# A change to a kernel

A Trainium2 kernel in Tile. Each change is traced through the code before it is run; then its result is given, and at the end why.

## The inputs

From the reference program:

~~~python
D_MODEL = 1024
BATCH = 1
SEQ = 256
DEPTH = 2
RET_HEADS = 4
RET_DK = 256
RET_DV = 512
RET_CHUNK = 128
MLA_HEADS = 8
MLA_NOPE = 128
MLA_ROPE = 64
MLA_V = 128
MLA_Q_RANK = 256
MLA_KV_RANK = 256
ATTN_Q_BLOCK = 128
MOBA_HEADS = 16
MOBA_DH = D_MODEL // MOBA_HEADS
MOBA_BLOCK = 256
MOBA_TOPK = 3
MOBA_Q_CHUNK = 32
ROPE_THETA = 10000.0
LN_EPS = 1e-5
RMS_EPS = 1e-6
NEG = -1e30
DN_ALPHA = (2.0 * DEPTH) ** 0.25
DN_BETA = (8.0 * DEPTH) ** -0.25
N_EVEN = (DEPTH + 1) // 2
N_ODD = DEPTH // 2
RET_W = RET_HEADS * RET_DV
MLA_W = MLA_HEADS * MLA_V
MOBA_W = MOBA_HEADS * MOBA_DH
EVEN_SPLITS = (RET_HEADS * RET_DK, RET_HEADS * RET_DK, RET_W, RET_W,
               MLA_Q_RANK, MLA_KV_RANK, MLA_ROPE, MLA_W)
EVEN_IN = sum(EVEN_SPLITS)
ODD_SPLITS = (MOBA_W, MOBA_W, MOBA_W, MOBA_W)
ODD_IN = sum(ODD_SPLITS)
kernel_name = "hybrid_retention_mla_moba_deepnorm"
_drawn_inputs = setup_inputs
def setup_inputs(seed: int = 0) -> dict:
    key = jax.random.key(seed)
    ks = jax.random.split(key, 16)
    f32 = jnp.float32
    nrm = lambda k, shape, fan_in, gain=1.0: jax.random.normal(k, shape, f32) * (gain * fan_in ** -0.5)
    x = jax.random.normal(ks[0], (BATCH, SEQ, D_MODEL), f32)
    offs = jax.random.randint(ks[1], (BATCH, 1), 0, 1024, dtype=jnp.int32)
    positions = (offs + jnp.arange(SEQ, dtype=jnp.int32)[None, :]).astype(jnp.int32)
    return {
        "x": x,
        "positions": positions,
        "w_in_even": nrm(ks[2], (N_EVEN, D_MODEL, EVEN_IN), D_MODEL),
        "q_norm_even": 1.0 + 0.02 * jax.random.normal(ks[3], (N_EVEN, MLA_Q_RANK), f32),
        "w_uq_even": nrm(ks[4], (N_EVEN, MLA_Q_RANK, MLA_HEADS * (MLA_NOPE + MLA_ROPE)), MLA_Q_RANK),
        "kv_norm_even": 1.0 + 0.02 * jax.random.normal(ks[5], (N_EVEN, MLA_KV_RANK), f32),
        "w_ukv_even": nrm(ks[6], (N_EVEN, MLA_KV_RANK, MLA_HEADS * (MLA_NOPE + MLA_V)), MLA_KV_RANK),
        "w_out_even": nrm(ks[7], (N_EVEN, RET_W + MLA_W, D_MODEL), RET_W + MLA_W, DN_BETA),
        "w_in_odd": nrm(ks[8], (N_ODD, D_MODEL, ODD_IN), D_MODEL),
        "w_out_odd": nrm(ks[9], (N_ODD, MOBA_W, D_MODEL), MOBA_W, DN_BETA),
        "ln_g": 1.0 + 0.02 * jax.random.normal(ks[10], (DEPTH, D_MODEL), f32),
        "ln_b": 0.02 * jax.random.normal(ks[11], (DEPTH, D_MODEL), f32),
    }
def setup_inputs(seed=0):
    import zlib
    import numpy as np
    out = dict(_drawn_inputs(seed))
    spreads = {}
    factors = {'q_norm_even': 8.0, 'w_uq_even': 2.955, 'kv_norm_even': 8.0}
    for name, (base, spread) in spreads.items():
        noise = np.random.default_rng([zlib.crc32(name.encode()), seed]).standard_normal(out[name].shape)
        drawn = base * np.exp(spread * noise) if base else spread * noise
        out[name] = __import__('jax').numpy.asarray(drawn.astype(out[name].dtype))
    for name, factor in factors.items():
        out[name] = (out[name] * factor).astype(out[name].dtype)
    return out
~~~

## The kernel

This version passes the check below.

~~~python
import math
from contextlib import ExitStack
import numpy as np
import concourse.bass as bass
import concourse.tile as tile
from concourse import mybir
from concourse._compat import with_exitstack
F32 = mybir.dt.float32
F32R = mybir.dt.float32r
BF16 = mybir.dt.bfloat16
I32 = mybir.dt.int32
AF = mybir.ActivationFunctionType
OP = mybir.AluOpType
AX = mybir.AxisListType
P = 128
S = 256
NT = S // P
DM = 1024
KD = DM // P
RH, RDK, RDV = 4, 256, 512
MH, MN, MR, MV = 8, 128, 64, 128
CH, CD = 16, 64
LN_EPS = 1e-5
RMS_EPS = 1e-6
ALPHA = 4.0 ** 0.25
THETA = 10000.0
MAGIC = 12582912.0
PI_HI = 3.1415925
WBUFS = 6
TAIL = 5
HOLD = 5
SCO = 6, 4, 5, 8
CPT = 3, 3, 4, 5
MRG = 1, 2, 2, 6
CSC = 3, 3, 3, 3
CAV = 4, 4, 4, 1
MSC = 2, 2, 2, 2
MPT = 5, 4, 3, 3
MAV = 3, 1, 3, 3
VAL = 1, 2, 1, 1
LAT1, LAT2, QR = 5, 2, 7
WARM = 8
BY_DVE = 1
CSK = 6
DECK = 7
OFF = np.cumsum([0, 1024, 1024, 2048, 2048, 256, 256, 64, 1024])
O_RQ, O_RK, O_RV, O_RG, O_MQ, O_MKV, O_MKR, O_MG = [int(v) for v in OFF[:8]]
def _r(a, n):
    return list(range(a, a + n))
def _plan():
    units = []
    def block(name, mat, cols, ks=_r(0, KD)):
        n = DM // len(cols)
        for i in range(0, len(ks), n):
            units.append((name, mat, ks[i:i + n], cols))
    mcols = _r(O_MQ, 256) + _r(O_MKR, 32), _r(O_MKV, 256) + _r(O_MKR + 32, 32)
    for k in range(KD):
        for cols in mcols if k == 0 else (mcols[0] + mcols[1],):
            units.append(("m", "in0", [k], cols))
    assert len(units) == KD + 1
    order = []
    for r in range(RH):
        order += _r(4 * r, 4) + _r(16 + 2 * r, 2) if r < RH - 1 else _r(16 + 2 * r, 2) + _r(4 * r, 4)
    def even_head(h, mid=None):
        ev = [h * RDK + 2 * i for i in range(RDK // 2)]
        od = [c + 1 for c in ev]
        block("qk", "in0", [O_RQ + c for c in ev + od] + [O_RK + c for c in ev + od])
        if mid:
            mid(h)
        block("v", "in0", _r(O_RV + h * RDV, RDV))
        block("g", "in0", _r(O_RG + h * RDV, RDV))
    def even_pair(h):
        block("mg", "in0", _r(O_MG + 256 * h, 256))
        w = MN + MR
        a, b = 2 * h * w, (2 * h + 1) * w
        units.append(("uq", "uq", [0, 1], _r(a, MN) + _r(b, MN)))
        w = MN + MV
        a, b = 2 * h * w, (2 * h + 1) * w
        units.append(("ukv", "ukv", [0, 1], _r(a, MN) + _r(b, MN) + _r(a + MN, MV) + _r(b + MN, MV)))
    even_head(0)
    units.append(("uqr", "uq", [0, 1], sum((_r(h * (MN + MR) + MN, MR) for h in range(MH)), [])))
    for h in range(RH):
        if h:
            even_head(h, even_pair if h == RH - 1 else None)
        if h == 2:
            for j in range(2):
                block("oa", "out0", _r(512 * j, 512), order[:12])
        if h < RH - 1:
            even_pair(h)
    block("ob", "out0", _r(0, DM), order[12:])
    for i in range(2):
        block("v", "in1", _r(2 * DM + 512 * i, 512))
    for i in range(4):
        for j, n in enumerate("qk"):
            c = j * DM + 256 * i
            block(n, "in1", sum((_r(c + CD * a + 32 * e, 32) for e in range(2) for a in range(4)), []))
        block("g", "in1", _r(3 * DM + 256 * i, 256))
    block("o1", "out1", _r(0, DM))
    return units, order
PLAN, OUT_ORDER = _plan()
CST = {}
DEC = []
def _consts():
    parts, n = [], 0
    def add(name, a):
        nonlocal n
        CST[name] = (n, n + a.shape[1])
        n += a.shape[1]
        parts.append(np.asarray(a, np.float32))
    i = np.arange(P)
    add("ident", np.eye(P))
    add("mask", np.concatenate([np.zeros((P, P)), np.where(i[None, :] <= i[:, None], 0.0, -1e30)], 1))
    inv_r = np.float32(1.0) / np.power(np.float32(THETA), np.linspace(0.0, 1.0, RDK // 2, dtype=np.float32))
    add("inv_r", inv_r.astype(np.float32)[:, None])
    d = np.arange(0, MR, 2, dtype=np.float32) / np.float32(MR)
    inv = np.float32(1.0) / np.power(np.float32(THETA), d)
    add("inv", np.broadcast_to(inv.astype(np.float32)[None, :], (P, MR // 2)))
    q = np.arange(S)
    for h in range(RH):
        rel = (q[None, :] - i[:, None]).astype(np.float64)
        lg = math.log(1.0 - 2.0 ** (-5.0 - h))
        DEC.append(np.where(rel >= 0, np.exp(lg * np.maximum(rel, 0.0)), 0.0) * RDK ** -0.5)
    for name, width in (("gq", 2), ("gkv", 2), ("posn", NT), ("pos", S)):
        CST[name] = (n, n + width)
        n += width
    return np.ascontiguousarray(np.concatenate(parts, 1)), n
CONSTS, NCST = _consts()
DECAY = np.ascontiguousarray(np.stack(DEC, 1), np.float32)
@with_exitstack
def trunk(ctx, tc, x, lng, lnb, w, cst, dec, out):
    nc = tc.nc
    cp = ctx.enter_context(tc.tile_pool(name="const", bufs=1))
    wp = ctx.enter_context(tc.tile_pool(name="weights", bufs=1))
    even = ctx.enter_context(ExitStack())
    wk = even.enter_context(tc.tile_pool(name="even", bufs=1))
    ps = ctx.enter_context(tc.tile_pool(name="psum", bufs=1, space=bass.MemoryType.PSUM))
    def pp(name):
        return ps.tile([P, 512], F32, name=name, tag="pp", bufs=4)
    def at(name):
        return ps.tile([P, 512], F32, name=name, tag="at", bufs=4)
    def mm3(o, a, b, ca, cb, start=False, stop=False):
        nc.tensor.matmul(o, ca(a[0]), cb(b[0]), start=start, stop=False, skip_group_check=True)
        nc.tensor.matmul(o, ca(a[1]), cb(b[0]), start=False, stop=False, skip_group_check=True)
        state["mm"] = nc.tensor.matmul(o, ca(a[0]), cb(b[1]), start=False, stop=stop, skip_group_check=True)
    def split_to(hi, lo, src):
        done = nc.scalar.activation(hi, src, AF.Copy)
        nc.vector.tensor_tensor(lo, src, hi.bitcast(F32), op=OP.subtract)
        return done
    def split(src, shape, name, pool=None, tag=None, bufs=1):
        pool = pool or wk
        tag = tag or name
        hi = pool.tile(shape, F32R, name=name + "_h", tag=tag + "_h", bufs=bufs)
        lo = pool.tile(shape, F32R, name=name + "_l", tag=tag + "_l", bufs=bufs)
        split_to(hi, lo, src)
        return hi, lo
    state = {"u": 0, "off": 0, "tick": 0}
    def fetch(name, extra=0, home=None):
        tag, _, ks, cols = PLAN[state["u"]]
        assert tag == name, (tag, name)
        n = len(ks) * len(cols) + extra
        raw = wk.tile([P, n], F32, name="raw", tag=home) if home else wp.tile([P, n], F32, name="raw", tag="raw", bufs=4)
        nc.sync.dma_start(raw, bass.AP(tensor=w.tensor, offset=w.offset + state["off"], ap=[[n, P], [1, n]]))
        state["u"] += 1
        state["off"] += n * P
        return raw, n, ks, cols
    def load(name, tags=None, raw=None):
        raw, n, ks, cols = raw or fetch(name)
        return ks, [t.rearrange("p (k c) -> p k c", c=len(cols)) for t in wsplit(raw, n, tags)]
    def wsplit(raw, n, tags):
        if not tags:
            return split(raw, [P, n], "w", wp, "w", WBUFS)
        hi, lo = [wk.tile([P, n], F32R, name="w_" + t, tag=t) for t in tags]
        split_to(hi, lo, raw)
        return hi, lo
    todo = []
    def add(task, wait=1):
        todo.append([state["tick"] + wait, task])
    def tick():
        state["tick"] += 1
        for entry in list(todo):
            if entry[0] > state["tick"]:
                continue
            try:
                with tc.issue_after(state["mm"].ins):
                    wait = next(entry[1])
            except StopIteration:
                todo.remove(entry)
                continue
            entry[0] = state["tick"] + (wait or 1)
            if wait:
                return
    def until(ready):
        while not ready():
            tick()
    idle = wk.tile([P, 512], BF16, name="idle", tag="sd")
    nc.vector.memset(idle, 0.0)
    halfpi = cp.tile([P, 1], F32, name="halfpi")
    nc.vector.memset(halfpi, math.pi / 2)
    warm = cp.tile([P, 1], F32, name="warm")
    nc.scalar.activation(warm, halfpi, AF.Sin)
    mhalf = cp.tile([P, 2], F32, name="mhalf")
    nc.vector.memset(mhalf, -0.5)
    pidle = at("pidle")
    for _ in range(WARM):
        nc.tensor.matmul(pidle, idle[:, :P], idle, start=True, stop=True)
    xT_hi = cp.tile([P, KD, S], F32R, name="xT_hi")
    xT_lo = cp.tile([P, KD, S], F32R, name="xT_lo")
    def x_rows(k):
        return xT_hi[:, k, :], xT_lo[:, k, :]
    cs = cp.tile([P, NCST], F32, name="cs")
    decay = wk.tile([P, RH, S], F32, name="decay", tag="decay")
    def cc(name):
        a, b = CST[name]
        return cs[:, a:b]
    ident = cc("ident")
    mask = cc("mask")
    gqn, gkvn = cc("gq"), cc("gkv")
    posn_i, pos_i = cc("posn").bitcast(I32), cc("pos").bitcast(I32)
    pm = [[(pp, at)[j](f"pm{t}{j}") for j in range(2)] for t in range(NT)]
    xn = [cp.tile([P, DM], F32, name=f"xn{t}") for t in range(NT)]
    homes = [None] * 4 + [n + e for n in ("rqk", "mqk", "rv") for e in ("_h", "_l")]
    first = [fetch("m", 0 if i == 1 else S, homes[i]) for i in range(KD + 1)]
    def x_low(k, raw):
        nc.vector.tensor_tensor(xT_lo[:, k, :], raw[:, :S], xT_hi[:, k, :].bitcast(F32), op=OP.subtract)
    for i, (raw, n, ks, cols) in enumerate(first):
        k = ks[0]
        if i != 1:
            at_act = nc.scalar.activation(xT_hi[:, k, :], raw[:, :S], AF.Copy)
            if i >= BY_DVE:
                x_low(k, raw)
            for at_k, dst, src in ((2, cs[:, 3 * P:], cst[:, 3 * P:]), (CSK, cs[:, :3 * P], cst[:, :3 * P]),
                                   (DECK, decay, dec)):
                if k == at_k:
                    with tc.issue_after(at_act.ins):
                        nc.scalar.dma_start(dst, src)
        m = len(cols)
        if i < BY_DVE:
            hi, lo = [wp.tile([P, m], F32R, name="w_" + e, tag="w_" + e, bufs=WBUFS) for e in "hl"]
            wv = hi, lo
            wr = raw[:, n - m:]
            nc.vector.tensor_copy(hi, wr)
            if i != 1:
                x_low(k, raw)
            nc.vector.tensor_tensor(lo, wr, hi.bitcast(F32), op=OP.subtract)
        else:
            wv = wsplit(raw[:, n - m:], m, None)
        blocks = [(max(i2, int(i == 1)), i2, t) for i2 in range(m // 288) for t in range(NT)]
        xs = x_rows(k)
        for e, (a, b) in enumerate(((0, 0), (1, 0), (0, 1))):
            for j, i2, t in blocks:
                state["mm"] = nc.tensor.matmul(pm[t][j][:, :288], xs[a][:, t * P:(t + 1) * P],
                                               wv[b][:, i2 * 288:(i2 + 1) * 288], start=k == 0 and e == 0,
                                               stop=k == KD - 1 and e == 2, skip_group_check=True)
    H2 = MR // 2
    cosr = wk.tile([P, S], F32, name="cosr")
    sinr = wk.tile([P, 2, S], F32, name="sinr")
    cosn = cp.tile([P, NT, H2], F32, name="cosn")
    sinn = cp.tile([P, NT, 2, H2], F32, name="sinn")
    posn = cp.tile([P, NT], F32, name="posn")
    na = S + NT * H2
    ang = wk.tile([P, 2 * S], F32, name="ang", tag="rot_a")[:, :na]
    rounds = wk.tile([P, 2 * S], F32, name="rounds", tag="rot_b")[:, :na]
    nc.vector.tensor_copy(posn, posn_i)
    for t in range(NT):
        nc.vector.tensor_scalar(ang[:, S + t * H2:S + (t + 1) * H2], cc("inv"), posn[:, t:t + 1], None, op0=OP.mult)
    nc.vector.tensor_copy(ang[:, :S], pos_i)
    nc.vector.tensor_scalar(ang[:, :S], ang[:, :S], cc("inv_r"), None, op0=OP.mult)
    nc.vector.tensor_scalar(rounds, ang, 1.0 / (2 * math.pi), MAGIC, op0=OP.mult, op1=OP.add)
    nc.vector.tensor_scalar(rounds, rounds, -MAGIC, None, op0=OP.add)
    rest = 2 * math.pi
    parts = []
    for bits in (2.0 ** -2, 2.0 ** -5, 2.0 ** -15, 2.0 ** -22):
        c = math.floor(rest / bits) * bits
        parts.append(c)
        rest -= c
    parts.append(rest)
    for c in parts:
        nc.vector.scalar_tensor_tensor(ang, rounds, -c, ang, op0=OP.mult, op1=OP.add)
    nc.vector.tensor_scalar(ang, ang, -PI_HI, PI_HI, op0=OP.max, op1=OP.min)
    nc.vector.scalar_tensor_tensor(rounds, ang, -1.0, ang, op0=OP.mult, op1=OP.max)
    angn, absn = [z[:, S:].rearrange("p (t d) -> p t d", t=NT) for z in (ang, rounds)]
    for cos, sin, z, za in ((cosn, [sinn[:, :, i, :] for i in range(2)], angn, absn),
                            (cosr, [sinr[:, i, :] for i in range(2)], ang[:, :S], rounds[:, :S])):
        for i, d in enumerate(sin):
            nc.scalar.activation(d, z, AF.Sin, scale=(1.0, -1.0)[i])
        nc.scalar.activation(cos, za, AF.Sin, bias=halfpi, scale=-1.0)
    def rope(src, t, nt, nh, dst, tag=None):
        b = wk.tile([P, nt * nh * MR], F32, name="rope_b", tag=tag or f"rope_b{nt * nh}")
        def v(z, d):
            return z.rearrange("p (t n d) -> p t n d", t=nt, d=d)
        c4 = cosn[:, t:t + nt, None, :].to_broadcast([P, nt, 2 * nh, H2])
        nc.vector.tensor_tensor(v(dst, H2), v(src, H2), c4, op=OP.mult)
        s4 = sinn[:, t:t + nt, :, :].rearrange("p t a d -> p t (a d)")[:, :, None, :].to_broadcast([P, nt, nh, MR])
        nc.vector.tensor_tensor(v(b, MR), v(src, MR), s4, op=OP.mult)
        bv, dv = [z.rearrange("p (n a d) -> p n a d", a=2, d=H2) for z in (b, dst)]
        nc.vector.tensor_tensor(dv, dv, bv[:, :, ::-1, :], op=OP.add)
    def transposed(srcs, n, hi, lo):
        for d in range(0, n, 2):
            pt = at("pt")
            pv = pt.rearrange("p (k s) -> p k s", k=2)
            for t in range(NT):
                for k in range(2):
                    nc.tensor.transpose(pv[:, k, t * P:(t + 1) * P], srcs[t][:, (d + k) * P:(d + k + 1) * P], ident)
            split_to(hi[:, d:d + 2, :], lo[:, d:d + 2, :], pv)
    lat = []
    got_qpe = []
    def latents():
        for j, g in ((0, gqn), (1, gkvn)):
            r = wk.tile([P, NT], F32, name=f"rms{j}")
            for t in range(NT):
                junk = wk.tile([P, 256], F32, name="junk", tag="og")
                nc.scalar.activation(junk, pm[t][j][:, :256], AF.Square, accum_out=r[:, t:t + 1])
            nc.vector.tensor_scalar(r, r, 1.0 / 256, RMS_EPS, op0=OP.mult, op1=OP.add)
            rs = wk.tile([P, NT], F32, name=f"rrms{j}")
            nc.gpsimd.tensor_tensor(rs, r, mhalf, op=OP.pow)
            nt = wk.tile([P, NT, 256], F32, name="latn", tag="rT_h", bufs=2)
            latn = [nt[:, t, :] for t in range(NT)]
            for t in range(NT):
                nc.scalar.activation(latn[t], pm[t][j][:, :256], AF.Copy, scale=rs[:, t:t + 1])
            lat.append((latn, g))
        mks = []
        for t in range(NT):
            mk = wk.tile([P, MR], F32, name="mk", tag="mk", bufs=2)
            for j in range(2):
                nc.vector.tensor_copy(mk[:, j * H2:(j + 1) * H2], pm[t][j][:, 256:288])
            mks.append(mk)
        yield LAT1
        both = [wk.tile([P, 4, S], F32R, name="lat_" + e, tag="lat_" + e) for e in "hl"]
        for j in range(2):
            latn, g = lat[j]
            pt = at("pt")
            pv = pt.rearrange("p (k s) -> p k s", k=2)
            for t in range(NT):
                for k in range(2):
                    nc.tensor.transpose(pv[:, k, t * P:(t + 1) * P], latn[t][:, k * P:(k + 1) * P], ident)
            hi, lo = [z[:, 2 * j:2 * j + 2, :] for z in both]
            for k in range(2):
                nc.scalar.activation(hi[:, k, :], pv[:, k, :], AF.Copy, scale=g[:, k:k + 1])
                nc.vector.scalar_tensor_tensor(lo[:, k, :], pv[:, k, :], g[:, k:k + 1],
                                               hi[:, k, :].bitcast(F32), op0=OP.mult, op1=OP.subtract)
            lat[j] = (hi, lo)
        kds = []
        for t in range(NT):
            kd = wk.tile([P, 2, MR], F32, name="kd", tag="kd", bufs=2)
            rope(mks[t], t, 1, 1, kd[:, 0, :])
            nc.vector.tensor_copy(kd[:, 1, :], kd[:, 0, :])
            kds.append(kd)
        yield LAT2
        pk = at("pk")
        for t in range(NT):
            nc.tensor.transpose(pk[:, t * P:(t + 1) * P], kds[t].rearrange("p a d -> p (a d)"), ident)
        lat.append(split(pk[:, :S], [P, S], "kpe"))
        yield 1
    def block_proj(name, lhs, tiles, nk=KD):
        done = 0
        while done < nk:
            ks, wv = load(name)
            for i, k in enumerate(ks):
                for t in range(NT):
                    mm3(tiles[t], lhs(k), wv, lambda z: z[:, t * P:(t + 1) * P], lambda z: z[:, i, :],
                        start=done == 0, stop=done == nk - 1)
                done += 1
            tick()
    def blockT_proj(name, o):
        ov = o.rearrange("p (c s) -> p c s", c=2)
        for _ in range(2):
            ks, wv = load(name)
            for i, k in enumerate(ks):
                for c in range(2):
                    mm3(ov[:, c, :], wv, x_rows(k), lambda z: z[:, i, c * P:(c + 1) * P], lambda z: z,
                        start=k == 0 and c == 0, stop=k == KD - 1)
            tick()
    def gate(src, shape, name, bufs):
        s = wk.tile(shape, F32, name=name, tag=name, bufs=bufs)
        nc.scalar.activation(s, src, AF.Tanh, scale=0.5)
        nc.vector.scalar_tensor_tensor(s, s, 1.0, src, op0=OP.add, op1=OP.mult)
        return s
    def rstd_of(stats, eps, half):
        mv = wk.tile([P, 2], F32, name="mv", tag="mv", bufs=4)
        nc.vector.bn_aggr(mv, stats)
        r = wk.tile([P, 2], F32, name="rstd", tag="rstd", bufs=4)
        sc = 4.0 if half else 1.0
        nc.vector.tensor_scalar(r[:, 1:2], mv[:, 1:2], eps, sc, op0=OP.add, op1=OP.mult)
        nc.gpsimd.tensor_tensor(r[:, 0:1], r[:, 1:2], mhalf[:, :1], op=OP.pow)
        nc.vector.scalar_tensor_tensor(r[:, 1:2], mv[:, 0:1], -1.0, r[:, 0:1], op0=OP.mult, op1=OP.mult)
        return r
    catT = {}
    def retention(h, mid=None):
        pq, pkk = pp("pq"), pp("pkk")
        v4 = [z.rearrange("p (c s) -> p c s", c=2) for z in (pq, pkk)]
        for _ in range(KD // 2):
            ks, wv = load("qk")
            for i, k in enumerate(ks):
                for c in range(4):
                    mm3(v4[c // 2][:, c % 2, :], wv, x_rows(k), lambda z: z[:, i, c * P:(c + 1) * P],
                        lambda z: z, start=k == 0 and c % 2 == 0, stop=k == KD - 1)
            tick()
        qkT = []
        both = [wk.tile([P, 4, S], F32R, name="rqk_" + e, tag="rqk_" + e) for e in "hl"]
        for n, p in enumerate(v4):
            a = wk.tile([P, 2, S], F32, name="rot_a", tag="rot_a")
            b = wk.tile([P, 2, S], F32, name="rot_b", tag="rot_b")
            nc.vector.tensor_tensor(a, p, cosr[:, None, :].to_broadcast([P, 2, S]), op=OP.mult)
            nc.vector.tensor_tensor(b, p, sinr, op=OP.mult)
            nc.vector.tensor_tensor(a, a, b[:, ::-1, :], op=OP.add)
            qkT.append([z[:, 2 * n:2 * n + 2, :] for z in both])
            split_to(*qkT[n], a)
        qT, kT = qkT
        got = {}
        def scores():
            pst = at("pst")
            for c in range(2):
                mm3(pst[:, :S], kT, qT, lambda z: z[:, c, :P], lambda z: z[:, c, :], start=c == 0, stop=c == 1)
            for c in range(2):
                mm3(pst[:, S:S + P], kT, qT, lambda z: z[:, c, P:], lambda z: z[:, c, P:], stop=c == 1)
            sd = wk.tile([P, S + P], F32, name="sd", tag="sd")
            nc.vector.tensor_tensor(sd[:, :S], pst[:, :S], decay[:, h, :], op=OP.mult)
            nc.vector.tensor_tensor(sd[:, S:], pst[:, S:S + P], decay[:, h, :P], op=OP.mult)
            got["sT"] = split(sd, [P, S + P], "sT")
            yield 1
        def values():
            while "v" not in got or "sT" not in got:
                yield 0
            sT, v = got["sT"], got["v"]
            po = [at("po") for t in range(NT)]
            mm3(po[0], sT, v[0], lambda z: z[:, :P], lambda z: z, start=True, stop=True)
            mm3(po[1], sT, v[0], lambda z: z[:, P:S], lambda z: z, start=True)
            mm3(po[1], sT, v[1], lambda z: z[:, S:], lambda z: z, stop=True)
            got["o"] = []
            for t in range(NT):
                st = wk.tile([P, 6], F32, name="st", tag="st", bufs=2)
                nc.vector.bn_stats(st, po[t])
                r = rstd_of(st, LN_EPS, True)
                o = wk.tile([P, RDV], F32, name="ro", tag="ro", bufs=2)
                state["late"] = nc.scalar.activation(o, po[t], AF.Identity, scale=r[:, 0:1], bias=r[:, 1:2])
                got["o"].append(o)
            yield 1
        def merge():
            while "o" not in got:
                yield 0
            for t in range(NT):
                nc.vector.tensor_tensor(got["o"][t], got["o"][t], got["g"][t], op=OP.mult)
            yield MRG[h]
            hi = wk.tile([P, 4, S], F32R, name=f"rT{h}_h", tag="rT_h", bufs=2)
            lo = wk.tile([P, 4, S], F32R, name=f"rT{h}_l", tag="rT_l", bufs=2)
            transposed(got["o"], 4, hi, lo)
            for i in range(4):
                catT[4 * h + i] = (hi[:, i, :], lo[:, i, :])
            yield 1
        add(scores(), SCO[h])
        if mid:
            mid(h)
        pvv = [pp("pv") for t in range(NT)]
        block_proj("v", x_rows, pvv)
        vh = wk.tile([P, NT, RDV], F32R, name="rv_h", tag="rv_h")
        vl = wk.tile([P, NT, RDV], F32R, name="rv_l", tag="rv_l")
        for t in range(NT):
            split_to(vh[:, t, :], vl[:, t, :], pvv[t])
        got["v"] = [(vh[:, t, :], vl[:, t, :]) for t in range(NT)]
        add(values(), VAL[h])
        pg = [pp("pg") for t in range(NT)]
        block_proj("g", x_rows, pg)
        got["g"] = [gate(pg[t], [P, RDV], "rgate", 2) for t in range(NT)]
        add(merge())
    def softmax(sc, scale, tag, pb):
        nh = len(sc)
        prob = wk.tile([P, nh, 3 * P], F32, name="prob", tag="prob", bufs=pb)
        nm = wk.tile([P, 2, nh], F32, name=tag + "_m", tag=tag + "_m", bufs=3)
        sm = wk.tile([P, 2, nh], F32, name=tag + "_s", tag=tag + "_s", bufs=3)
        parts = ((0, P), (P, P + S))
        for j in range(nh):
            for i, (a, b) in enumerate(parts):
                neg = wk.tile([P, S], F32, name="neg", tag="neg", bufs=4)
                nc.vector.tensor_tensor_reduce(out=neg[:, :b - a], in0=sc[j][:, a:b], in1=mask[:, S - b + a:],
                                               scale=-scale, scalar=3e38, op0=OP.add, op1=OP.min,
                                               accum_out=nm[:, i, j:j + 1])
                nc.scalar.activation(prob[:, j, a:b], neg[:, :b - a], AF.Exp, bias=nm[:, i, j:j + 1], scale=-1.0,
                                     accum_out=sm[:, i, j:j + 1])
        rinv = wk.tile([P, 2, nh], F32, name=tag + "_i", tag=tag + "_i", bufs=3)
        nc.vector.tensor_scalar(sm, sm, 2.0, None, op0=OP.mult)
        nc.vector.reciprocal(rinv, sm)
        for j in range(nh):
            for i, (a, b) in enumerate(parts):
                nc.scalar.activation(prob[:, j, a:b], prob[:, j, a:b], AF.Copy, scale=rinv[:, i, j:j + 1])
        return prob
    def causal_scores(o, q, k):
        for t, a, n in ((0, 0, P), (1, P, S)):
            mm3(o[:, a:a + n], q, k, lambda y: y[:, t * P:(t + 1) * P], lambda y: y[:, :n], start=t == 0)
    def paired_scores(o, q, k, start):
        for t, c, n in ((0, 0, P), (1, P, S)):
            for i, (x, y) in enumerate(((0, 0), (1, 0), (0, 1))):
                for a in range(2):
                    rs = slice(a * MR, (a + 1) * MR)
                    nc.tensor.matmul(o[a][:, c:c + n], q[x][rs, t * P:(t + 1) * P], k[y][rs, :n],
                                     start=start and t == 0 and i == 0, stop=i == 2, skip_group_check=True)
    def prob_T(prob, j, tag, bufs):
        pt = at("ppt")
        for b in range(3):
            nc.tensor.transpose(pt[:, b * P:(b + 1) * P], prob[:, j, b * P:(b + 1) * P], ident)
        return split(pt[:, :3 * P], [P, 3 * P], tag, bufs=bufs)
    def av(o, pT, v, cols, start):
        mm3(o, v, pT, lambda z: z[:, 0, cols], lambda z: z[:, :S], start=start)
        mm3(o[:, P:], v, pT, lambda z: z[:, 1, cols], lambda z: z[:, S:], stop=True)
    def rotary_queries():
        _, wv = load("uqr")
        pr = [pp("pr") for t in range(NT)]
        for t in range(NT):
            for k in range(2):
                mm3(pr[t], lat[0], wv, lambda z: z[:, k, t * P:(t + 1) * P], lambda z: z[:, k, :],
                    start=k == 0, stop=k == 1)
        qr = []
        for t in range(NT):
            z = wk.tile([P, MH * MR], F32, name="qr", tag="ro", bufs=2)
            rope(pr[t], t, 1, MH, z, "rot_b")
            qr.append(z)
        hi, lo = [wk.tile([P, MH // 2, S], F32R, name="qpe_" + e) for e in "hl"]
        lat.append((hi, lo))
        def later():
            while 3 not in catT:
                yield 0
            transposed(qr, MH // 2, hi, lo)
            got_qpe.append(1)
            yield 1
        add(later(), QR)
        tick()
    def mla(p):
        qlat, kvlat, kpe, qpe = lat
        pg = pp("pmg")
        blockT_proj("mg", pg)
        sg = gate(pg, [P, 512], "mgate", 1)
        both = [wk.tile([P, 4, S], F32R, name="mqk_" + e, tag="mqk_" + e) for e in "hl"]
        def nope(wv, l, n):
            pn = pp("pn")
            pv = pn.rearrange("p (a s) -> p a s", a=2)
            for k in range(2):
                for a in range(2):
                    mm3(pv[:, a, :], wv, l, lambda z: z[:, k, a * P:(a + 1) * P], lambda z: z[:, k, :],
                        start=k == 0 and a == 0, stop=k == 1)
            hi, lo = [z[:, 2 * n:2 * n + 2, :] for z in both]
            split_to(hi, lo, pv)
            return hi, lo
        _, uq = load("uq")
        qn = nope(uq, qlat, 0)
        tick()
        _, ukv = load("ukv")
        kn = nope(ukv, kvlat, 1)
        pvv = pp("pvv")
        for t in range(NT):
            for k in range(2):
                mm3(pvv[:, t * 256:(t + 1) * 256], kvlat, ukv, lambda z: z[:, k, t * P:(t + 1) * P],
                    lambda z: z[:, k, 256:512], start=t == 0 and k == 0, stop=k == 1)
        v = split(pvv.rearrange("p (t c) -> p t c", t=NT), [P, NT, 256], "mv")
        tick()
        def attend():
            while not got_qpe:
                yield 0
            sc = [at("sc") for a in range(2)]
            for a in range(2):
                causal_scores(sc[a], [z[:, a, :] for z in qn], [z[:, a, :] for z in kn])
            paired_scores(sc, [z[:, p, :] for z in qpe], kpe, False)
            prob = softmax(sc, (MN + MR) ** -0.5, "msm", 1)
            yield MPT[p]
            pTs = [prob_T(prob, a, "pT", 2) for a in range(2)]
            yield MAV[p]
            po = at("pom")
            pov = po.rearrange("p (a s) -> p a s", a=2)
            for a in range(2):
                av(pov[:, a, :], pTs[a], v, slice(a * P, (a + 1) * P), start=a == 0)
            og = wk.tile([P, 2, S], F32, name="mog", tag="og")
            nc.vector.tensor_tensor(og, pov, sg.rearrange("p (a s) -> p a s", a=2), op=OP.mult)
            hi, lo = split(og, [P, 2, S], f"mT{p}", tag="mT", bufs=2)
            for i in range(2):
                catT[16 + 2 * p + i] = (hi[:, i, :], lo[:, i, :])
            yield 1
        add(attend(), MSC[p])
    def out_proj(name, ks, src, last, between, pieces, spare=(), nxt=""):
        acc = [[(a, b, (pp if a % 512 == 0 else at)("acc")) for a, b in pieces[t]] for t in range(NT)]
        def part(n, wv, t, cols=None):
            for a, b, o in [cols] if cols else acc[t]:
                mm3(o[:, :b - a], src[ks[n]], wv, lambda z: z[:, t * P:(t + 1) * P],
                    lambda z: z[:, 0, a:b], start=n == 0, stop=n == len(ks) - 1)
        n0 = len(ks) - last
        early = [load(name)[1] for _ in range(3)]
        for t in range(NT):
            for n in range(3):
                until(lambda: ks[n] in src)
                part(n, early[n], t)
                tick()
        for n in range(3, n0):
            _, wv = load(name)
            until(lambda: ks[n] in src)
            for t in range(NT):
                part(n, wv, t)
            tick()
        held = [load(name, spare[i] if i < len(spare) else None)[1] for i in range(last)]
        ahead = [(n, load(n)) for n in nxt]
        for cols in acc[0]:
            for n in range(last):
                until(lambda: ks[n0 + n] in src)
                part(n0 + n, held[n], 0, cols)
                tick()
        assert not todo
        turns = between(0, acc[0])
        for cols in acc[1]:
            for n in range(last):
                if turns and cols is acc[1][-1] and n >= last - 2:
                    turns.pop(0)()
                part(n0 + n, held[n], 1, cols)
        return ahead, between(1, acc[1])
    def layer_norm(y, acc, alpha, g, b, square, after):
        n = len(acc)
        parts = [slice(a, e) for a, e, _ in acc]
        r = wk.tile([P, 2], F32, name="lr", tag="lr", bufs=2)
        mv = wk.tile([P, 2], F32, name="lmv", tag="lmv", bufs=2)
        def total(j, sl, **kw):
            if "normed" in state:
                with tc.issue_after(state.pop("normed").ins):
                    return total(j, sl, **kw)
            nc.vector.scalar_tensor_tensor(y[:, sl], y[:, sl], alpha, acc[j][2][:, :sl.stop - sl.start],
                                           op0=OP.mult, op1=OP.add, **kw)
        if square:
            sm = wk.tile([P, n + 1], F32, name="lsm", tag="lst", bufs=2)
            for j, sl in enumerate(parts):
                total(j, sl, accum_out=sm[:, j:j + 1])
            nc.vector.tensor_tensor(sm[:, 0:1], sm[:, 0:1], sm[:, 1:2], op=OP.add)
            nc.vector.tensor_scalar(mv[:, 0:1], sm[:, 0:1], 1.0 / DM, None, op0=OP.mult)
            nc.vector.tensor_scalar(mv[:, 1:2], sm[:, 0:1], -1.0 / DM, None, op0=OP.mult)
            sq = wk.tile([P, DM], F32, name="lsq", tag="lsq")
            nc.scalar.activation(sq, y, AF.Square, bias=mv[:, 1:2], accum_out=sm[:, n:n + 1])
            nc.vector.tensor_scalar(r[:, 1:2], sm[:, n:n + 1], 1.0 / DM, LN_EPS, op0=OP.mult, op1=OP.add)
        else:
            st = wk.tile([P, n, 6], F32, name="lst", tag="lst", bufs=2)
            for j, sl in enumerate(parts):
                total(j, sl)
                nc.vector.bn_stats(st[:, j, :], y[:, sl])
            nc.vector.bn_aggr(mv, st)
            nc.vector.tensor_scalar(r[:, 1:2], mv[:, 1:2], LN_EPS, None, op0=OP.add)
        nc.gpsimd.tensor_tensor(r[:, 0:1], r[:, 1:2], mhalf[:, :1], op=OP.pow)
        for sl in parts[:2]:
            nc.vector.scalar_tensor_tensor(y[:, sl], y[:, sl], mv[:, 0:1], g[:, sl], op0=OP.subtract, op1=OP.mult)
        for j, sl in enumerate(parts):
            if j > 1:
                nc.vector.scalar_tensor_tensor(y[:, sl], y[:, sl], mv[:, 0:1], g[:, sl], op0=OP.subtract, op1=OP.mult)
            state["normed"] = nc.vector.scalar_tensor_tensor(y[:, sl], y[:, sl], r[:, 0:1], b[:, sl],
                                                             op0=OP.mult, op1=OP.add)
            if after:
                after(j, sl)
    def affine_rows(layer, tags):
        pair = []
        for src, tag in zip((lng, lnb), tags):
            tl = wk.tile([P, DM], F32, name=f"{tag}_ln{layer}", tag=tag)
            nc.scalar.dma_start(tl, bass.AP(tensor=src.tensor, offset=src.offset + layer * DM, ap=[[0, P], [1, DM]]))
            pair.append(tl)
        return pair
    add(latents())
    for h in range(RH):
        retention(h, mla if h == RH - 1 else None)
        if h == 2:
            with tc.issue_after(state["late"].ins):
                for t in range(NT):
                    nc.scalar.dma_start(xn[t], x[t * P:(t + 1) * P, :])
            for j in range(2):
                sl = slice(j * 512, (j + 1) * 512)
                pa = [pp("pa") for t in range(NT)]
                block_proj("oa", lambda k: catT[k], pa, 12)
                for t in range(NT):
                    nc.vector.scalar_tensor_tensor(xn[t][:, sl], xn[t][:, sl], ALPHA, pa[t],
                                                   op0=OP.mult, op1=OP.add)
        if h == 0:
            rotary_queries()
        if h < RH - 1:
            mla(h)
    rows = affine_rows(0, ("decay", "rv_h"))
    def after_even(t, acc):
        def turn(j):
            d = 4 * j
            pt = at("pt")
            pv = pt.rearrange("p (k s) -> p k s", k=4)
            for i in range(4):
                nc.tensor.transpose(pv[:, i, :], xn[t][:, (d + i) * P:(d + i + 1) * P], ident)
            sl = (slice(None), slice(d, d + 4), slice(t * P, (t + 1) * P))
            state["turned"] = split_to(xT_hi[sl], xT_lo[sl], pv)
        layer_norm(xn[t], acc, 1.0, *rows, False, None)
        return [lambda: turn(0), lambda: turn(1)]
    held, turns = out_proj("ob", OUT_ORDER[12:], catT, TAIL, after_even, [((0, 512), (512, 1024))] * 2,
             [[n + e for e in ("_h", "_l")] for n in ("rqk", "mqk", "lat", "qpe")], "v" * HOLD)
    even.close()
    wk = ctx.enter_context(tc.tile_pool(name="odd", bufs=1))
    rows = affine_rows(1, ("lng", "lnb"))
    oT = {}
    cost = wk.tile([P, S], F32, name="cost")
    sint = wk.tile([P, 2, S], F32, name="sint")
    four = wk.tile([P, 2, NT, 4, H2], F32, name="four")
    for e, z in enumerate((cosn, sinn[:, :, 0, :])):
        nc.vector.tensor_copy(four[:, e], z[:, :, None, :].to_broadcast([P, NT, 4, H2]))
    def tables():
        pt = at("pt")
        for e in range(2):
            for t in range(NT):
                nc.tensor.transpose(pt[:, e * S + t * P:e * S + (t + 1) * P],
                                    four[:, e, t].rearrange("p a d -> p (a d)"), ident)
        nc.scalar.activation(cost, pt[:, :S], AF.Copy)
        for i in range(2):
            nc.scalar.activation(sint[:, i, :], pt[:, S:], AF.Copy, scale=(1.0, -1.0)[i])
    def quad_scores(o, q, k):
        for t, c, n in ((0, 0, P), (1, P, S)):
            for i, (x, y) in enumerate(((0, 0), (1, 0), (0, 1))):
                for e in range(2):
                    for a in range(4):
                        rs = slice(a * 32, (a + 1) * 32)
                        nc.tensor.matmul(o[a][:, c:c + n], q[x][rs, e, t * P:(t + 1) * P], k[y][rs, e, :n],
                                         start=t == 0 and i == 0 and e == 0, stop=i == 2 and e == 1,
                                         skip_group_check=True)
    def attend_odd(q, qT, kT, v, got):
        st = {}
        def first():
            sc = [at("sc") for a in range(4)]
            quad_scores(sc, qT, kT)
            for d in range(2):
                st[d] = softmax(sc[2 * d:2 * d + 2], CD ** -0.5, "csm", 2)
        def second():
            for d in range(2):
                st[d] = [prob_T(st[d], a, "pT", 4) for a in range(2)]
        def third():
            for d in range(2):
                po = at("poc")
                pov = po.rearrange("p (a s) -> p a s", a=2)
                for a in range(2):
                    c = (q % 2) * S + d * P + a * CD
                    av(pov[:CD, a, :], st[d][a], v, slice(c, c + CD), start=a == 0)
                og = wk.tile([P, S], F32, name="cog", tag="og", bufs=2)
                for a in range(2):
                    rs = slice(a * CD, (a + 1) * CD)
                    nc.vector.tensor_tensor(og[rs, :], pov[:CD, a, :], got["g"][rs, d * S:(d + 1) * S], op=OP.mult)
                oT[2 * q + d] = split(og, [P, S], f"oT{2 * q + d}")
        first()
        yield CPT[q]
        second()
        yield CAV[q]
        while "g" not in got:
            yield 0
        third()
        yield 1
    vs = []
    for i in range(2):
        vs.append([pp("pvo") for t in range(NT)])
    def value_chunk(i, wv, ks, t):
        for j, k in enumerate(ks):
            mm3(vs[i][t], x_rows(k), wv, lambda z: z[:, t * P:(t + 1) * P], lambda z: z[:, j, :],
                start=k == 0, stop=k == KD - 1)
    for t in range(NT):
        for n, (_, (ks, wv)) in enumerate(held):
            if turns and n == len(held) - 1:
                turns.pop(0)()
                turns.pop(0)()
            value_chunk(n // 4, wv, ks, t)
    tables()
    values = []
    for n in range(len(held), 8):
        if "turned" in state:
            with tc.issue_after(state.pop("turned").ins):
                ks, wv = load("v")
        else:
            ks, wv = load("v")
        for t in range(NT):
            value_chunk(n // 4, wv, ks, t)
        tick()
    for i in range(2):
        hi, lo = [wk.tile([P, NT, 512], F32R, name=f"cv{i}_{e}") for e in "hl"]
        for t in range(NT):
            split_to(hi[:, t, :], lo[:, t, :], vs[i][t])
        values.append((hi, lo))
    def rotated(n):
        pj = pp("pj")
        blockT_proj(n, pj)
        pv = pj.rearrange("p (c s) -> p c s", c=2)
        a = wk.tile([P, 2, S], F32, name="rot_a", tag="rot_a")
        b = wk.tile([P, 2, S], F32, name="rot_b", tag="rot_b")
        nc.vector.tensor_tensor(a, pv, cost[:, None, :].to_broadcast([P, 2, S]), op=OP.mult)
        nc.vector.tensor_tensor(b, pv, sint, op=OP.mult)
        nc.vector.tensor_tensor(a, a, b[:, ::-1, :], op=OP.add)
        return split(a, [P, 2, S], f"c{n}", bufs=2)
    for q in range(4):
        got = {}
        qT, kT = rotated("q"), rotated("k")
        add(attend_odd(q, qT, kT, values[q // 2], got), CSC[q])
        pg = pp("pg")
        blockT_proj("g", pg)
        got["g"] = gate(pg, [P, 512], "cgate", 2)
    def after_odd(t, acc):
        def store(j, cols):
            (nc.sync, nc.scalar, nc.sync)[j].dma_start(out[t * P:(t + 1) * P, cols], xn[t][:, cols])
        if t == 0:
            state.pop("normed")
        layer_norm(xn[t], acc, ALPHA, *rows, t == 0, store)
    out_proj("o1", _r(0, 8), oT, TAIL, after_odd,
             (((0, 512), (512, 1024)), ((0, 512), (512, 768), (768, 1024))))
    assert state["u"] == len(PLAN)
def _pack(mats, xt):
    out = []
    for u, (name, m, ks, cols) in enumerate(PLAN):
        a = mats[m].reshape(-1, P, mats[m].shape[1])
        a = a[ks][:, :, cols].transpose(1, 0, 2).reshape(P, -1)
        if name == "m" and u != 1:
            a = np.concatenate([xt[ks[0]], a], 1)
        out.append(a.reshape(-1))
    return np.concatenate(out)
def kernel(x, positions, w_in_even, q_norm_even, w_uq_even, kv_norm_even, w_ukv_even,
           w_out_even, w_in_odd, w_out_odd, ln_g, ln_b):
    import concourse.bacc as bacc
    from concourse.bass_utils import run_bass_kernel_spmd
    A = np.asarray
    mats = {"in0": A(w_in_even)[0], "uq": A(w_uq_even)[0], "ukv": A(w_ukv_even)[0], "out0": A(w_out_even)[0],
            "in1": A(w_in_odd)[0], "out1": A(w_out_odd)[0]}
    xs = A(x)[0]
    pos = np.ascontiguousarray(A(positions)[0], np.int32).view(np.float32)
    arrays = {
        "x": np.ascontiguousarray(xs),
        "lng": np.ascontiguousarray(A(ln_g)),
        "lnb": np.ascontiguousarray(A(ln_b)),
        "w": _pack(mats, xs.T.reshape(KD, P, S)),
        "cst": np.concatenate([CONSTS, A(q_norm_even)[0].reshape(2, P).T, A(kv_norm_even)[0].reshape(2, P).T,
                               pos.reshape(NT, P).T, np.broadcast_to(pos, (P, S))], 1),
        "dec": DECAY,
    }
    nc = bacc.Bacc("TRN2", target_bir_lowering=False, num_devices=1)
    args = {}
    for n, a in arrays.items():
        args[n] = nc.dram_tensor(n, a.shape, mybir.dt.from_np(a.dtype), kind="ExternalInput").ap()
    args["out"] = nc.dram_tensor("out", (S, DM), F32, kind="ExternalOutput").ap()
    with tile.TileContext(nc, schedule_with_timeline_sim=True) as tc:
        with tc.manual_schedule(engines={mybir.EngineType.PE}):
            trunk(tc, **args)
    r = run_bass_kernel_spmd(nc, [arrays], core_ids=[0])
    return r.results[0]["out"].reshape(1, S, DM)
~~~

## The check

Each version is built for the chip and then run in the instruction-level simulator with its race detector on. The run must end, and the outputs must be finite and agree with the reference within bounds. A version can fail by a data race, a semaphore race, a deadlock, NaN or inf, wrong values, a read of memory that it has not written, or a refusal by the build. The simulator fills memory that was never written with NaN and refuses most reads of bytes that still belong to an earlier tile. Tile gives a tile its slot at its first write; tiles of one tag take their slots in the order in which the code first writes them, while other ready work may be reordered; a deadlock over slots is found when the kernel is built.

## Change 1, to the kernel above

~~~diff
--- before.py
+++ after.py
@@ -711,36 +711,56 @@
                         nc.tensor.matmul(o[a][:, c:c + n], q[x][rs, e, t * P:(t + 1) * P], k[y][rs, e, :n],
                                          start=t == 0 and i == 0 and e == 0, stop=i == 2 and e == 1,
                                          skip_group_check=True)
-    def attend_odd(q, qT, kT, v, got):
-        st = {}
-        def first():
-            sc = [at("sc") for a in range(4)]
-            quad_scores(sc, qT, kT)
+    def attend_odd(q, qT, kT, prev, own):
+        def products(o, pT, v, cols, start):
+            for c, pc, j, st, sp in ((slice(0, S), slice(0, S), 0, start, False), (slice(P, S), slice(S, S + P), 1, False, True)):
+                for i, (x, y) in enumerate(((0, 0), (1, 0), (0, 1))):
+                    state["mm"] = nc.tensor.matmul(o[:, c], v[x][:, j, cols], pT[y][:, pc], start=st and i == 0,
+                                                   stop=sp and i == 2, skip_group_check=True)
+                    yield
+        def block(turn, av):
             for d in range(2):
-                st[d] = softmax(sc[2 * d:2 * d + 2], CD ** -0.5, "csm", 2)
-        def second():
-            for d in range(2):
-                st[d] = [prob_T(st[d], a, "pT", 4) for a in range(2)]
-        def third():
-            for d in range(2):
-                po = at("poc")
-                pov = po.rearrange("p (a s) -> p a s", a=2)
+                if av:
+                    po = pp("poc")
+                    pov = po.rearrange("p (a s) -> p a s", a=2)
+                pts = []
                 for a in range(2):
-                    c = (q % 2) * S + d * P + a * CD
-                    av(pov[:CD, a, :], st[d][a], v, slice(c, c + CD), start=a == 0)
-                og = wk.tile([P, S], F32, name="cog", tag="og", bufs=2)
-                for a in range(2):
-                    rs = slice(a * CD, (a + 1) * CD)
-                    nc.vector.tensor_tensor(og[rs, :], pov[:CD, a, :], got["g"][rs, d * S:(d + 1) * S], op=OP.mult)
-                oT[2 * q + d] = split(og, [P, S], f"oT{2 * q + d}")
-        first()
+                    if av:
+                        c = (av["q"] % 2) * S + d * P + a * CD
+                        steps = products(pov[:CD, a, :], av["pT"][d][a], av["v"], slice(c, c + CD), a == 0)
+                    if turn:
+                        pt = at("ppt")
+                        for b in range(3):
+                            if av:
+                                next(steps)
+                            nc.tensor.transpose(pt[:, b * P:(b + 1) * P], turn["prob"][d][:, a, b * P:(b + 1) * P], ident)
+                        pts.append(split(pt[:, :3 * P], [P, 3 * P], "pT", bufs=8))
+                    if av:
+                        for _ in steps:
+                            pass
+                if turn:
+                    turn["pT"][d] = pts
+                if av:
+                    og = wk.tile([P, S], F32, name="cog", tag="og", bufs=2)
+                    for a in range(2):
+                        rs = slice(a * CD, (a + 1) * CD)
+                        nc.vector.tensor_tensor(og[rs, :], pov[:CD, a, :], av["g"][rs, d * S:(d + 1) * S], op=OP.mult)
+                    n = 2 * av["q"] + d
+                    oT[n] = split(og, [P, S], f"oT{n}")
+        sc = [at("sc") for a in range(4)]
+        quad_scores(sc, qT, kT)
+        own["prob"] = [softmax(sc[2 * d:2 * d + 2], CD ** -0.5, "csm", 2) for d in range(2)]
+        own["pT"] = {}
         yield CPT[q]
-        second()
+        while prev and "g" not in prev:
+            yield 0
+        block(own, prev)
         yield CAV[q]
-        while "g" not in got:
-            yield 0
-        third()
-        yield 1
+        if q == 3:
+            while "g" not in own:
+                yield 0
+            block(None, own)
+            yield 1
     vs = []
     for i in range(2):
         vs.append([pp("pvo") for t in range(NT)])
@@ -780,13 +800,13 @@
         nc.vector.tensor_tensor(b, pv, sint, op=OP.mult)
         nc.vector.tensor_tensor(a, a, b[:, ::-1, :], op=OP.add)
         return split(a, [P, 2, S], f"c{n}", bufs=2)
+    got = [dict(q=q, v=values[q // 2]) for q in range(4)]
     for q in range(4):
-        got = {}
         qT, kT = rotated("q"), rotated("k")
-        add(attend_odd(q, qT, kT, values[q // 2], got), CSC[q])
+        add(attend_odd(q, qT, kT, got[q - 1] if q else None, got[q]), CSC[q])
         pg = pp("pg")
         blockT_proj("g", pg)
-        got["g"] = gate(pg, [P, 512], "cgate", 2)
+        got[q]["g"] = gate(pg, [P, 512], "cgate", 3)
     def after_odd(t, acc):
         def store(j, cols):
             (nc.sync, nc.scalar, nc.sync)[j].dma_start(out[t * P:(t + 1) * P, cols], xn[t][:, cols])
~~~

### Trace

**Step 1. The diff, hunk by hunk.**
- Hunk 1a: `attend_odd` takes `prev, own`. New generator `products` emits the six matmuls of `av`, one per `next`.
- Hunk 1b: new `block(turn, av)` interleaves the transposes of one head group with the value products of the group before. `po` moves from `at("poc")` to `pp("poc")`. Tag `pT` goes from `bufs=4` to `bufs=8`.
- Hunk 1c: scores and softmax are inlined, `own["prob"]` is stored, and the products of group q run in the generator of q+1. Group 3 runs its own last.
- Hunk 2: four `got` dicts, and tag `cgate` goes from 2 to 3 buffers.

**Step 2. Do the six matmuls keep their meaning?**
`for i, (x, y) in enumerate(((0, 0), (1, 0), (0, 1)))` pairs v hi with pT hi, v lo with pT hi, and v hi with pT lo, as `mm3(o, v, pT, ...)` did. The first `c` covers columns 0:256 with `pT[:, 0:256]` and `j=0`. The second covers 128:256 with `pT[:, 256:384]` and `j=1`. These are the old `av` calls.

Could an interleaved transpose clear the `has_written` bits of the open sum? The Trainium skill's PSUM page says a first matmul clears the whole 2 KiB bank on the quadrants it writes. The transposes write `pt = at("ppt")`, a separate bank-sized tile, so the sum in `poc` survives. For `a=1` no start flag is given. The `a=0` start left the bits of columns 256:512 clear, so the first `a=1` product overwrites. Closed by `start=st and i == 0` with `a == 0`.

**Step 3. Are the generator counts right?**
With both `turn` and `av`, three `next(steps)` run in the `b` loop, then `for _ in steps` drains the other three. With `turn` None all six are drained. With `av` None no `steps` is touched, since each use is guarded. No StopIteration escapes, because 3 is less than 6.

**Step 4. SBUF space.**
Growth is 4·2·1536 = 12288 B for `pT` and 2048 B for `cgate`.
The odd pool afterwards, in bytes per partition:
- `lng`/`lnb` 8192, `cost`/`sint`/`four` 5120, `prob` 6144, `csm_*` 288, `neg` 4096
- `pT` 24576, `og` 2048, `oT*` 16384, `cv*` 16384, `rot_*` 4096
- `cq`/`ck` 16384, `cgate` 6144, `lr`/`lmv`/`lst` 256, `lsq` 4096

The sum is 114208. With const 28192 (padded to 32 B) and weights 65536 it is 207936, which is about 4,900 below about 212,800.

The even pool sits on the same base. Its sum is:
- `sd` 1536, `decay` 4096, `rT` 16384, `rqk`/`mqk`/`rv` 24576, `cosr`/`sinr` 3072, `rot` 4096, `og` 2048
- rms 128, `mk` 512, `lat` 8192, `kd` 1024, `rope_b1` 256, `kpe` 2048, `sT` 3072, small statistics 320
- `ro` 4096, `rgate` 4096, `prob` 3072, `msm` 288, `neg` 4096, `pT` 6144, `qpe` 8192, `mgate` 2048, `mv` 4096, `mT` 8192, layer-norm statistics 256

That is 115936, more than the new odd pool, and it fits. `even.close()` frees it first, so space holds.

**Step 5. The tick timetable.**
Let t be the tick count after `rotated("k")` of q=0. Each q costs six ticks.
- q=0: added for t+3. Scores at t+3, and `CPT[0]=3` gives the block at t+6 with `prev` None.
- q=1: added at t+6, scores at t+9, block at t+12 with `av=got[0]`. This writes `oT[0]`, `oT[1]`.
- q=2: added at t+12, scores at t+15, `CPT[2]=4` gives the block at t+19, inside the g projection of q=3. This writes `oT[2]`, `oT[3]`.
- q=3: added at t+18, due at t+21. The g projection of q=3 ends at t+20, so all of this generator runs inside `out_proj`.

**Step 6. Do `pT`, `prob` and gate slots suffice?**
At t+12 the four `pT` pairs of group 0 are live and four more are written: eight slots. At t+19 the pairs of group 2 take those of group 0, last read at t+12. `prob` has two slots. Group 1 writes at t+9 after the transposes at t+6, and the later groups follow suit. Gates 0, 1 and 2 fill three slots, and gate 3 takes that of gate 0, read at t+12. Nothing here is circular.

**Step 7. Does `pp` hold the `poc` tiles during the q loop?**
First-write order on `pp` around t+12 is q1, k1, g1, q2, k2, poc, poc, g2. The first `poc` needs the slot of k1 and the second that of g1; both have their readers traced earlier. g2 needs q2's slot, also read. At t+19 the order is poc, poc, g2, q3, k3, g3, poc, poc; the two new ones take g2's and q3's slots, whose readers do not depend on them. These two groups get through.

**Step 8. Does `pp` still have a slot for group 3, inside `out_proj`?**
The accumulators are `(pp if a % 512 == 0 else at)("acc")` over `((0, 512), (512, 1024))` and `((0, 512), (512, 768), (768, 1024))`. The starts 0 and 512 are `pp` for both t. Only 768 is `at`. That is four `pp` tiles for four slots.

With `TAIL = 5` and eight entries, `n0 = 3`. The early loop goes:
- t=0, n=0: `oT[0]` exists, `part` writes two `pp` accumulators. Tick t+21 emits the scores of group 3 and yields `CPT[3]=5`, so the next is t+26.
- t=0, n=1 and n=2: ticks t+22 and t+23.
- t=1, n=0: two more `pp` accumulators and one `at`. Now `pp` is full. Tick t+24 ends group 2's generator.
- t=1, n=1 and n=2: ticks t+25 and t+26. At t+26 `block(own, prev)` runs with `av=got[2]` and `po = pp("poc")`.

The first product of that `poc` needs a fifth `pp` slot. Can an accumulator be released first? Each is read only by `total` in `layer_norm`, called from `between(0, ...)` and `between(1, ...)`. Those come after the `held` loop with `until(lambda: ks[n0 + n] in src)` and `part(n0 + n, held[n], 0, cols)`, which multiplies `oT[3]` to `oT[7]`. `oT[4]` is the split of `og`, and `og` reads `pov` of this very `poc`. So `poc` waits for an accumulator's slot, and the accumulator waits for matmuls that read what `poc` produces.

**Step 9. Can reordering break the ring?**
The tensor queue is under `manual_schedule`, so its order is as written. Tiles of one tag also take their first writes in code order, so `poc` cannot overtake the four accumulators. The last `block(None, own)` asks for two more `pp` tiles with the same result. The removed form used `at("poc")`, where only the 768 piece was resident, so three slots kept moving.

**Step 10. Weighing.**
Matmul order, PSUM bits, SBUF space and the other tags hold. The ring over the four `pp` slots is certain on every schedule and arises when the program is built. The forecast is a slot deadlock: four `acc` tiles hold tag `pp` while the `poc` tiles of groups 2 and 3 wait for it.

Verdict before the run: it deadlocks (chance of passing: 3 in 100).

### Result

The version deadlocked.

~~~text
DeadlockException: Deadlock detected!
Tile poc_4836 (needed by I-4838, InstMatmult from kernel.py::718) is waiting for a slot of tag 'pp' of pool 'psum' (bufs=4); all of that tag's slots are held by acc_4672, acc_4673, acc_4674, acc_4675.
If the tiles on a line above must be live at the same time, raise bufs= for their tag or give some of them another tag.
  line 851, in kernel: with tile.TileContext(nc, schedule_with_timeline_sim=True) as tc:
~~~

## Trying a fix

Step 8 found this: `poc_4836` is the fifth `pp` tile, and `acc_4672` to `acc_4675` hold all four slots until `layer_norm`. The fault is `po = pp("poc")`. The repair takes `poc` off that tag; `at` keeps only the 768 piece resident.

~~~diff
--- before.py
+++ after.py
@@ -722,5 +722,5 @@
             for d in range(2):
                 if av:
-                    po = pp("poc")
+                    po = at("poc")
                     pov = po.rearrange("p (a s) -> p a s", a=2)
                 pts = []
~~~

With `at("poc")` no `pp` tile is needed while the accumulators live. In `out_proj` the 768 accumulator leaves three `at` slots: one `poc` and two `ppt` fit together, and the next `poc` takes a slot that `split` frees. The start flags still act in banks of their own. SBUF is unchanged, 5056 bytes short of the limit. The remaining risk is a fault behind the deadlock, such as in the interleaved products, but the counts hold. Chance of passing: 90 in 100.

The patched version passed the check.

The run confirms that no slot ring remains and that the values agree; the patched version was not run on a chip. The patch cures the fault for the check and adds no order beyond slot reuse. It gives up the move to `pp`: `poc` shares `at` with `sc` and `ppt` again. The interleaving stays. "5056 bytes short of the limit" is false: the margin is about 4,800, since `lr`/`lmv`/`lst` take 320.

## Why change 1 failed

A tile whose completion is needed to free a slot must not itself wait for that slot. The rule follows from the code and the deadlock message. Before the change `po = at("poc")` protected these lines: the same accumulators stood in `out_proj`, but in `at` only the piece starting at 768 sat for long.

On a chip. The build stops while the instructions are being ordered, so no program exists and nothing reaches a chip.

The trace in hindsight. Step 8 decided it and found the real ring, and the run of the patched version bears it out.

Step 4 is false in "`lr`/`lmv`/`lst` 256". In the odd pool `lst` is `[P, 3, 6]`, 72 bytes padded to 96, in two buffers, so the three tags take 320. The pool is 114272 bytes, the total 208000 and the margin about 4,800. Space still holds.

Step 8 is false in "Tick t+24 ends group 2's generator". `CAV[2]` is 4 and the block ran at t+19, so it ends at t+23; the t+26 block is unaffected.

The failing version left the value arithmetic of steps 2 and 3 not run. The patched version keeps those lines, and its outputs agreed with the reference.

To carry over. When a change moves a tile to another tag, count the slots of that tag that other tiles hold when it is first written. If they hold all of them, check whether the release of each needs what the moved tile produces.
